# A change to a kernel

A Trainium2 kernel in raw Bass. Each change is traced through the code before it is run; then its result is given, and at the end why.

## The inputs

From the reference program:

~~~python
D_MODEL = 1024
BATCH = 1
SEQ = 256
DEPTH = 1
N_MIXERS = 4
EPS = 1e-6
CONV_WIDTH = 31
HGRN_EXPAND = 128
HGRN_HEADS = D_MODEL // HGRN_EXPAND
HGRN_CHUNK = 64
POOL_WINDOWS = (2, 4, 8, 16)
POOL_GROUPS = len(POOL_WINDOWS)
POOL_DIM = D_MODEL // POOL_GROUPS
SB_HEADS = 16
SB_HEAD_DIM = D_MODEL // SB_HEADS
SB_BLOCK = 128
MOE_GROUPS = 4
MOE_EXPERTS_PER_GROUP = 8
MOE_EXPERTS = MOE_GROUPS * MOE_EXPERTS_PER_GROUP
MOE_TOP_K = 2
MOE_HIDDEN = D_MODEL // 2
MOE_BLOCK = 128
DEPTH_2 = 2
N_A = DEPTH_2 // 2
N_B = DEPTH_2 - N_A
H_A = 16
NOPE_A = 64
ROPE_A = 32
V_A = 64
Q_LORA = 768
KV_LORA = 256
WIDTH_A = H_A * V_A
QBLOCK = 128
H_B = 16
HD_B = 64
WIDTH_B = H_B * HD_B
MOBA_BLOCK = 256
MOBA_TOPK = 3
QCHUNK = 8
THETA = 10000.0
LN_EPS = 1e-5
RMS_EPS = 1e-6
ALPHA = (2 * DEPTH_2) ** 0.25
BETA = (8 * DEPTH_2) ** (-0.25)
_drawn_inputs = setup_inputs
def setup_inputs(seed=0):
    out = dict(first_inputs(seed))
    for name, value in second_inputs(seed + 1).items():
        if name != "x":
            out[name + "_2"] = value
    return out
def setup_inputs(seed=0):
    import zlib
    import numpy as np
    out = dict(_drawn_inputs(seed))
    spreads = {}
    factors = {'ada_b': 3.007,
     'norm_mix_g': 5.403,
     'conv_b_in': 8.0,
     'conv_b_dw': 7.356,
     'conv_ln_g': 4.909,
     'conv_ln_b': 6.692,
     'moe_b_rg': 8.0,
     'moe_b_re': 8.0,
     'mla_q_norm_2': 8.0,
     'mla_kv_norm_2': 8.0}
    for name, (base, spread) in spreads.items():
        noise = np.random.default_rng([zlib.crc32(name.encode()), seed]).standard_normal(out[name].shape)
        drawn = base * np.exp(spread * noise) if base else spread * noise
        out[name] = __import__('jax').numpy.asarray(drawn.astype(out[name].dtype))
    for name, factor in factors.items():
        out[name] = (out[name] * factor).astype(out[name].dtype)
    return out
~~~

## The kernel

This version passes the check below. Parts that the changes do not touch are left out, as marked.

~~~python
from contextlib import ExitStack
import numpy as np
import concourse.bass as bass
from concourse import mybir
ALU = mybir.AluOpType
ACT = mybir.ActivationFunctionType
F32 = mybir.dt.float32
I32 = mybir.dt.int32
AX = mybir.AxisListType
P = 128
T = 256
NT = T // P
D = 1024
KD = D // P
TAPS = 31
EXPERTS = 32
GROUPS = 4
PER_GROUP = EXPERTS // GROUPS
CHOICES = GROUPS + EXPERTS
HIDDEN = 512
KF = HIDDEN // P
SLOTS_A = 2 * T
WIN = 64
PADDED = SLOTS_A + WIN
NOWHERE = SLOTS_A
BIG = 1e30
EPS = 1e-6
LN_EPS = 1e-5
ALPHA = 4 ** 0.25
HEADS = 16
NOPE, ROPE = 64, 32
QK = NOPE + ROPE
HD = 64
KQ = 768 // P
KKV = 256 // P
SCALE_A = QK ** -0.5
SCALE_B = HD ** -0.5
SLOT = 4096
RING = 9
RING_C = 7
BODY = 3
LOOPS = EXPERTS // BODY
PEELED = EXPERTS - LOOPS * BODY
PE_TAPS = (3, 3, 3, 3, 3, 3, 3, 5)
POOL_TAPS = (8, 8, 8, 8, 8, 8, 8, 6)
PRODUCTS = 3
LAST = KD - 1
PE_ORDER = (0, 1, 2, 3, 4, 5, LAST, 6)
DIAGS = 8
SPLIT = 640
ROWS_AT = 13
GATES_AT = 13
C_IDENT, C_ONES = 0, P
R_STRICT, R_IOTA = 0, P
R_IOTA32 = R_IOTA
R_IOTA2 = P + SLOTS_A
R_COLS = 2 * P + SLOTS_A
A_MASK, A_COS, A_SIN = 0, T, 2 * T
A_COLS = 3 * T
B_COLS = 2 * T
VECTORS = [("ada_b", 48), ("conv_b_in", 16), ("norm_mix_g", 8), ("norm_ffn_g", 8), ("final_g", 8),
           ("conv_b_dw", 8), ("conv_ln_g", 8), ("conv_ln_b", 8), ("c", 8), ("mla_q_norm_2", 6),
           ("mla_kv_norm_2", 2), ("ln_g_2", 16), ("ln_b_2", 16), ("conv_w_dw", TAPS * KD)]
COL = {}
_at = 0
for _name, _n in VECTORS:
    COL[_name] = _at
    _at += _n
PAR = _at
def two_blocks(nc, A, out):
    with ExitStack() as ctx:
        def sb(name, shape, dt=F32):
            return ctx.enter_context(nc.sbuf_tensor(name, shape, dt))
        sems = {}
        def sem(name):
            if name not in sems:
                sems[name] = ctx.enter_context(nc.semaphore(name))
            return sems[name]
        R0 = RING * SLOT
        R = R0 + KD * T
        arena = sb("arena", [P, R + 13312])
        consts = sb("consts", [P, 2 * P])
        par = sb("par", [P, PAR])
        mod = sb("mod", [P, 48])
        der = sb("der", [P, 40])
        brow = sb("brow", [1, GROUPS + EXPERTS])
        table = sb("table", [1, 4 * EXPERTS + 4], I32)
        ps = [ctx.enter_context(nc.psum_tensor(f"bank{i}", [P, 512], F32)) for i in range(8)]
        def area(off, k, n):
            return arena[:, off:off + k * n].rearrange("p (k n) -> p k n", k=k)
        ident = consts[:, C_IDENT:C_IDENT + P]
        ones = consts[:, C_ONES:C_ONES + P]
        def col(name, j=0):
            return par[:, COL[name] + j:COL[name] + j + 1]
        a1, a2 = der[:, 8:16], der[:, 16:24]
# ... lines 96 to 98 left out
        sq = area(R + 2048, KD, T)
# ... lines 100 to 145 left out
        turned = area((RING_C + 1) * SLOT + 2048, KD, T)
        x_rows = area(R, NT, D)
        affine = area((RING_C + 1) * SLOT, 4, D)
        stats = area(R + 12312, NT, 20)
        def slot(s, k=KD, n=512):
            return arena[:, s * SLOT:s * SLOT + k * n].rearrange("p (k n) -> p k n", k=k)
        use, fills, reads = {}, [0] * 8, [0] * 8
        def plan(name, b, readers=1, counted=1):
            use[name] = (b, fills[b], reads[b], reads[b] + readers)
            fills[b] += counted
            reads[b] += readers
        plan("ms1", 3)
        for i in range(4):
            plan(("ada", i), i % 2)
            plan(("mod", i), 2)
        for j in range(KD):
            plan(("glu_a", j), 2 * (j % 2))
            plan(("glu_g", j), 2 * (j % 2) + 1)
        for j in range(KD):
            plan(("conv", j), 4 + j % 4, counted=0)
        plan("late", 0, counted=0)
        for i, b in ((4, 1), (6, 2), (8, 3)):
            plan(("ada", i), b)
            plan(("mod", i), b)
        plan("mean1", 4, readers=0)
        plan("var1", 5)
        for j in range(KD):
            plan(("proj1", j), j % 4)
        plan("ms2", 7)
        plan(("ada", 10), 6)
        plan(("mod", 10), 6)
        plan("logit_rows", 4)
        plan("logit", 5)
        for t in range(NT):
            for half in range(2):
                plan(("h2tok", t, half), 2 * t + half)
        plan("rank", 4, 1)
        for j in range(KD):
            plan(("gather", j), j % 4)
        BEFORE_EXPERTS = list(reads)
        for n in range(4):
            plan(("acc", n), 4 + n, readers=2, counted=0)
        plan("ms3", 7)
# ... lines 189 to 203 left out
        for layer in (0, 1):
# ... lines 205 to 226 left out
            for t in range(NT):
                for half in range(2):
                    if layer == 0:
                        plan(("back", t, half), 4 + 2 * t + half, readers=4)
        def may_fill(pe, name):
            b, _, before, _ = use[name]
            if before:
                pe.wait_ge(sem(f"bank{b}_read"), before)
            return ps[b]
        def filled(eng, name):
            b, n, _, _ = use[name]
            eng.wait_ge(sem(f"bank{b}_full"), n + 1)
            return ps[b]
        def full(name):
            return sem(f"bank{use[name][0]}_full")
        def read(name):
            return sem(f"bank{use[name][0]}_read")
        def moved(eng, name):
            b, _, _, after = use[name]
            eng.wait_ge(sem(f"bank{b}_read"), after)
        def partly_moved(eng, name, n):
            b, _, before, _ = use[name]
            eng.wait_ge(sem(f"bank{b}_read"), before + n)
        def adds_before(m):
            j = next(c for c in range(KD) if m < sum(POOL_TAPS[:c + 1]))
            return m - j if m > sum(POOL_TAPS[:j]) else m - j + 1
        def adds_through(j):
            return sum(POOL_TAPS[:j + 1]) - (j + 1)
        def rows_of(i):
            return sq[:, 0:2, :].rearrange("p j n -> p (j n)") if i == 10 else ada_rows
        def whole(s, n=SLOT):
            return arena[:, s * SLOT:s * SLOT + n]
        chunks = []
        def chunk(name, s, parts, last):
            chunks.append((name, s, parts, last))
        order = [("ada", i) for i in range(4)] + [("glu", i) for i in range(4)] \
# ... lines 263 to 271 left out
        CHUNKS_A = len(chunks)
        assert CHUNKS_A % RING == 0
        def next_c():
            return (RING_C - 1 + len(chunks) - CHUNKS_A) % RING_C
# ... lines 276 to 301 left out
        for i, (name, s, parts, _) in enumerate(chunks):
            if i == CHUNKS_A:
                EXPERT_BASE = list(count)
# ... lines 305 to 309 left out
        def arrived(eng, name):
            eng.wait_ge(sem(f"slot{place[name]}"), landed[name])
            return place[name]
# ... lines 313 to 315 left out
        GU_BANK, Y_BANK, T_BANK = ps[0], ps[1], ps[2]
        ACC = ps[4:8]
        C_T = BODY
        expert_w = [A["w_expert_gate"], A["w_expert_up"], A["w_expert_down"]]
        def overflow(eng):
            eng.wait_ge(sem("table_ready"), 1)
            most = eng.value_load(table[0:1, EXPERTS:EXPERTS + 1], min_val=0, max_val=T)
            return most > WIN
        S_P1, S_P2, S_W1, S_W2 = 1000, 1002, 1004, 1006
        block = ctx.enter_context(nc.Block())
        @block.sync
        def _(sp):
            def load(i):
                _, s, parts, _ = chunks[i]
                for dst, src in parts:
                    sp.dma_start(dst, src).then_inc(sem(f"slot{s}"), 16)
            for i in range(CHUNKS_A):
                if i >= RING:
                    filled(sp, chunks[i - RING][3])
                if chunks[i][0] == ("ada", 3):
                    half = SLOT // 2
                    s = chunks[i][1]
                    sp.dma_start(whole(s, half), A["w_ada"][3][:, 0:half]).then_inc(sem("ada_half"), 16)
                    sp.dma_start(arena[:, s * SLOT + half:(s + 1) * SLOT], A["w_ada"][3][:, half:SLOT]) \
                        .then_inc(sem(f"slot{s}"), 16)
                else:
                    load(i)
                if chunks[i][0] == ("ada", 1):
                    sp.dma_start(arena[:, R0:R], A["x_columns"]).then_inc(sem("x_in"), 16)
            def load_matrix(e, b, m):
                s = 3 * b + m
                src = expert_w[m][bass.ds(e, 1)].rearrange("e p n -> p (e n)")
                sp.dma_start(whole(s), src).then_inc(sem(f"slot{s}"), 16)
            for e in range(BODY):
                for m in range(3):
                    filled(sp, chunks[CHUNKS_A - RING + 3 * e + m][3])
                    load_matrix(e, e, m)
            def refill(e, b, freed_gate_up, freed_down):
                sp.wait_ge(gu_full, freed_gate_up)
                load_matrix(e + BODY, b, 0)
                load_matrix(e + BODY, b, 1)
                if freed_down is not None:
                    sp.wait_ge(y_full, freed_down)
                    load_matrix(e + (BODY - 1), (b - 1) % BODY, 2)
            for b in range(BODY):
                refill(b, b, b + 1, b or None)
            with sp.Fori(1, LOOPS - 1) as it:
                for b in range(BODY):
                    refill(it * BODY + b, b, it * BODY + (b + 1), it * BODY + b)
# ... lines 365 to 369 left out
            with sp.If(overflow(sp)):
# ... lines 371 to 376 left out
                sp.wait_ge(sem("over_done"), 3 * EXPERTS + 1)
            for i in range(CHUNKS_A, len(chunks)):
                n = i - CHUNKS_A
                s = chunks[i][1]
                if n >= RING_C:
                    filled(sp, chunks[i - RING_C][3])
                elif s == RING_C - 1:
                    sp.wait_ge(gu_full, LOOPS * BODY)
# ... lines 385 to 400 left out
        def _(pool):
# ... lines 402 to 425 left out
            pool.wait_ge(sem("diag_used"), made)
            pool.wait_ge(sem("pool_added"), adds_through(LAST))
            pool.wait_ge(sem("h2_ready"), KD)
            pool.memset(xg[:, :, SLOTS_A:PADDED], 0.0).then_inc(sem("pad_ready"), 1)
# ... lines 430 to 466 left out
            def scale_probs(n):
                pool.wait_ge(sem("sum_inverse"), n + 1)
                b = n % 4
                pool.tensor_scalar(prob[:, b, 0:P], prob[:, b, 0:P], srec[:, b, 0:1], 0.0, ALU.mult, ALU.add)
                pool.tensor_scalar(prob[:, b, P:3 * P], prob[:, b, P:3 * P], srec[:, b, 1:2], 0.0,
                                   ALU.mult, ALU.add).then_inc(sem("probs_ready"), 1)
# ... lines 473 to 503 left out
        def _(act):
            act.dma_start(par[:, :], A["vectors"]).then_inc(sem("par_in"), 16)
            act.dma_start(consts[:, :], A["k_base"]).then_inc(sem("consts_in"), 16)
            act.dma_start(brow[:, :], A["router_bias"]).then_inc(sem("router_in"), 16)
            def norm_std(name, n, eps):
                bank = filled(act, name)
                to = std if name in ("ms1", "var1", "ms2") else std2
                act.activation(to, bank[:, 0:T], ACT.Sqrt, bias=eps, scale=1.0 / n).then_inc(read(name), 1)
            act.wait_ge(sem("par_in"), 16)
            act.activation(cact[:, :, :], par[:, COL["c"]:COL["c"] + 8].unsqueeze(2).broadcast_to((P, KD, 32)),
                           ACT.Silu).then_inc(sem("c_ready"), 1)
            act.wait_ge(sem("x_in"), 16)
            for j in range(KD):
                act.activation(sq[:, j, :], xT[:, j, :], ACT.Square).then_inc(sem("squared0"), 1)
            def ada_row(i, at, n):
                bank = filled(act, ("ada", i))
                act.activation(rows_of(i)[:, at * P:(at + n) * P], bank[:, 0:n * P], ACT.Copy) \
                    .then_inc(read(("ada", i)), 1)
            ada_row(0, 0, 1)
            act.wait_ge(sem("eps_ready"), 2)
            norm_std("ms1", D, eps6)
            for i in (1, 2):
                ada_row(i, i, 1)
            for i in range(4):
                if i == 3:
                    ada_row(3, 3, 1)
                act.wait_ge(sem("a1_ready"), i + 1)
                act.activation(h[:, 2 * i, :], h[:, 2 * i, :], ACT.Identity, bias=mod[:, 2 * i:2 * i + 1],
                               scale=a1[:, 2 * i:2 * i + 1]).then_inc(sem("h_even"), 1)
            def sigmoid(j):
                bank = filled(act, ("glu_g", j))
                if j >= 4:
                    moved(act, ("glu_a", j - 4))
                act.activation(sg[:, j % 4, :], bank[:, 0:T], ACT.Sigmoid, bias=col("conv_b_in", KD + j)) \
                    .then_inc(read(("glu_g", j)), 1)
            def convolved(j):
                act.wait_ge(sem("sums_used"), j + 1)
                bank = ps[use[("conv", j)][0]]
                act.activation(y[:, j, :], bank[:, 0:T], ACT.Copy).then_inc(read(("conv", j)), 1)
            made = [0]
            def products(j, first, last):
                moved(act, ("glu_a", j))
                for i in range(first, min(last, POOL_TAPS[j])):
                    w, m = PE_TAPS[j] + i, made[0]
                    if m >= PRODUCTS:
                        act.wait_ge(sem("pool_added"), adds_before(m - PRODUCTS))
                    act.activation(product[:, m % PRODUCTS, :], u[:, j, w:w + T], ACT.Copy,
                                   scale=col("conv_w_dw", w * KD + j)).then_inc(sem("product_ready"), 1)
                    made[0] += 1
            sigmoid(0)
            for j in range(KD):
                products(j, 0, 4)
                if j < KD - 1:
                    sigmoid(j + 1)
                products(j, 4, 8)
                if j >= 2 and j < KD - 1:
                    convolved(j - 2)
            ada_row(4, 0, 2)
            convolved(5)
            ada_row(6, 2, 2)
            convolved(6)
            act.wait_ge(sem("sums_used"), KD)
            bank = ps[use["late"][0]]
            act.activation(y[:, LAST, :], bank[:, 0:T], ACT.Copy).then_inc(read("late"), 1)
            for j in range(KD):
                act.wait_ge(sem("centred1"), j + 1)
                act.activation(sq[:, j, :], y[:, j, :], ACT.Square).then_inc(sem("squared1"), 1)
            norm_std("var1", D, eps6)
            filled(act, ("mod", 4))
            ada_row(8, 0, 2)
            for j in range(KD):
                act.wait_ge(sem("normed1"), j + 1)
                act.activation(h[:, j, :], y[:, j, :], ACT.Silu, bias=col("conv_ln_b", j)) \
                    .then_inc(sem("act_ready"), 1)
            for j in range(KD):
                moved(act, ("proj1", j))
                act.activation(sq[:, j, :], xT[:, j, :], ACT.Square).then_inc(sem("squared2"), 1)
                if j == 0:
                    act.dma_start(rc, A["k_route"]).then_inc(sem("route_in"), 16)
                    act.dma_start(arena[:, R + 8704:R + 8704 + KD * CHOICES], A["w_router"][0]) \
                        .then_inc(sem("router_in"), 16)
            norm_std("ms2", D, eps6)
            for j in range(KD):
                act.wait_ge(sem("h2_scaled"), j + 1)
                act.activation(h2[:, j, :], scaled[:, j, :], ACT.Identity, bias=mod[:, 24 + j:25 + j]) \
                    .then_inc(sem("h2_ready"), 1)
            for t in range(NT):
                for half in range(2):
                    name = ("h2tok", t, half)
                    bank = filled(act, name)
                    act.activation(h2_tok[:, t, half * 512:(half + 1) * 512], bank[:, :], ACT.Copy) \
                        .then_inc(read(name), 1)
            filled(act, ("mod", 6))
            ada_row(10, 2, 2)
            act.wait_ge(sem("group_shifted"), 1)
            act.activation(small[:, 80:88], small[:, 80:88], ACT.Exp).then_inc(sem("group_exp"), 1)
# ... lines 600 to 604 left out
            def silu(full_sem, n, done):
                act.wait_ge(full_sem, n)
                act.activation(silu_g, GU_BANK[WIN:2 * WIN, :], ACT.Silu).then_inc(done, 1)
            def move_turned(full_sem, n, b, done):
                act.wait_ge(full_sem, n)
                act.activation(turned_e[b], T_BANK[:, :], ACT.Copy).then_inc(done, 1)
# ... lines 611 to 685 left out
            def out_norm(layer):
                for t in range(NT):
                    act.wait_ge(sem("moments_ready"), NT * layer + t + 1)
                    act.activation(stats[:, t, 14:15], stats[:, t, 13:14], ACT.Sqrt, bias=eps5) \
                        .then_inc(sem("row_deviation"), 1)
            def turned_back(t):
                name = ("back", t, 0)
                bank = filled(act, name)
                for j in range(KD // 2):
                    act.activation(xT[:, j, t * P:(t + 1) * P], bank[:, j * P:(j + 1) * P], ACT.Identity,
                                   bias=col("ln_b_2", j), scale=col("ln_g_2", j)).then_inc(read(name), 1)
# ... lines 697 to 719 left out
        def _(pe):
            pe.sem_inc(t_full, C_T)
            pe.wait_ge(sem("consts_in"), 16)
            def total(name, src, tiles, ready):
                bank = may_fill(pe, name)
                for k in range(tiles):
                    ready(k)
                    mm = pe.matmul(bank[:, 0:T], ones, src[:, k, :], start=(k == 0), stop=(k == tiles - 1))
                mm.then_inc(full(name), 1)
            def project(name, w, lo, m, rhs, k0=0, n=T, at=0, part=0, tiles=KD, done=True, ready=None):
                bank = ps[use[name][0]]
                for k in range(tiles):
                    if ready:
                        ready(k)
                    mm = pe.matmul(bank[part:part + m, at:at + n], w[:, k, lo:lo + m], rhs[:, k0 + k, :],
                                   start=(k == 0), stop=(k == tiles - 1))
                if done:
                    mm.then_inc(full(name), 1)
            def ada(first, n):
                pe.wait_ge(sem("c_ready"), 1)
                bank = may_fill(pe, ("ada", first))
                for i in range(n):
                    if first == 3:
                        pe.wait_ge(sem("ada_half"), 16)
                        w = slot(place["ada", 3])
                    else:
                        w = slot(arrived(pe, ("ada", first + i)))
                    for k in range(KD):
                        if first == 3 and k == KD // 2:
                            arrived(pe, ("ada", 3))
                        for c in range(4):
                            mm = pe.matmul(bank[32 * c:32 * c + 32, i * P:(i + 1) * P], cact[:, k, :],
                                           w[:, k, c * P:(c + 1) * P], start=(k == 0), stop=(k == KD - 1),
                                           skip_group_check=True)
                mm.then_inc(full(("ada", first)), 1)
            def ada_columns(first, at, n, to):
                bank = may_fill(pe, ("mod", first))
                moved(pe, ("ada", first))
                for i in range(n):
                    mm = pe.transpose(bank[:, to + i * P:to + (i + 1) * P],
                                      rows_of(first)[:, (at + i) * P:(at + i + 1) * P], ident)
                mm.then_inc(full(("mod", first)), 1)
            for b in range(4, 8):
                pe.matmul(ps[b][:, 0:T], ones, consts[:, 0:T], start=True, stop=True).then_inc(sem("primed"), 1)
            ada(0, 1)
            ada(1, 1)
            ada_columns(0, 0, 1, 0)
            total("ms1", sq, KD, lambda k: pe.wait_ge(sem("squared0"), k + 1))
            ada(2, 1)
            ada_columns(1, 1, 1, 0)
            ada_columns(2, 2, 1, 0)
            ada(3, 1)
            ada_columns(3, 3, 1, 0)
            def glu(j):
                w = slot(arrived(pe, ("glu", j // 2)))
                may_fill(pe, ("glu_a", j))
                project(("glu_a", j), w, (j % 2) * P, P, h,
                        ready=(lambda k: pe.wait_ge(sem("h_odd" if k % 2 else "h_even"), k // 2 + 1))
                        if j == 0 else None)
                may_fill(pe, ("glu_g", j))
                project(("glu_g", j), w, 256 + (j % 2) * P, P, h)
            made = [0]
            def convolve(j):
                n = PE_TAPS[j]
                if j == LAST:
                    to = may_fill(pe, "late")[:, 0:T]
                else:
                    to = ps[use[("conv", j)][0]][:, 0:T]
                    pe.wait_ge(sem("chain_odd" if j % 2 else "chain_even"), j // 2 + 1)
                pe.wait_ge(sem("u_edge"), 1)
                moved(pe, ("glu_a", j))
                for w in range(n):
                    pe.wait_ge(sem("diag_ready"), made[0] + 1)
                    mm = pe.matmul(to, diag[:, made[0] % DIAGS, :], u[:, j, w:w + T],
                                   start=(j == LAST and w == 0), stop=False, skip_group_check=True)
                    mm.then_inc(sem("diag_used"), 1)
                    made[0] += 1
                if j < LAST:
                    add_sum(j)
            def add_sum(j):
                to = ps[use["late" if j == LAST else ("conv", j)][0]][:, 0:T]
                pe.wait_ge(sem("pool_added"), adds_through(j))
                pe.matmul(to, ident, pool_sum[:, j % 2, :], start=False, stop=True, skip_group_check=True) \
                    .then_inc(sem("sums_used"), 1)
            for j in range(4):
                glu(j)
            for j in range(4):
                convolve(j)
                glu(4 + j)
            convolve(4)
            ada(4, 2)
            convolve(5)
            ada_columns(4, 0, 2, 2 * P)
            ada(6, 2)
            convolve(LAST)
            ada_columns(6, 2, 2, 2 * P)
            convolve(6)
            add_sum(LAST)
            total("mean1", y, KD, lambda k: moved(pe, ("conv", k)))
            total("var1", sq, KD, lambda k: pe.wait_ge(sem("squared1"), k + 1))
            ada(8, 2)
            ada_columns(8, 0, 2, 2 * P)
            for n in range(2):
                w = slot(arrived(pe, ("proj1", n)))
                for j in range(4 * n, 4 * n + 4):
                    may_fill(pe, ("proj1", j))
                    project(("proj1", j), w, (j % 4) * P, P, h,
                            ready=(lambda k: pe.wait_ge(sem("act_ready"), k + 1)) if j == 0 else None)
            total("ms2", sq, KD, lambda k: pe.wait_ge(sem("squared2"), k + 1))
            pe.wait_ge(sem("router_in"), 32)
            bank = may_fill(pe, "logit_rows")
            for k in range(KD):
                pe.wait_ge(sem("h2_ready"), k + 1)
                pe.matmul(bank[0:CHOICES, 0:T], wr[:, k, :], h2[:, k, :], start=(k == 0), stop=False)
            for t in range(NT):
                mm = pe.matmul(bank[0:CHOICES, t * P:(t + 1) * P], brow[0:1, :], ones[0:1, :],
                               start=False, stop=(t == NT - 1))
            mm.then_inc(full("logit_rows"), 1)
            def token_major(t, half):
                name = ("h2tok", t, half)
                bank = may_fill(pe, name)
                for j in range(4):
                    mm = pe.transpose(bank[:, j * P:(j + 1) * P], h2[:, 4 * half + j, t * P:(t + 1) * P], ident)
                mm.then_inc(full(name), 1)
            token_major(0, 0)
            bank = may_fill(pe, "logit")
            moved(pe, "logit_rows")
            for t in range(NT):
                mm = pe.transpose(bank[:, t * 64:t * 64 + CHOICES], logit_rows[:, t * P:(t + 1) * P],
                                  ident[0:CHOICES, 0:CHOICES])
            mm.then_inc(full("logit"), 1)
            token_major(0, 1)
            token_major(1, 0)
            token_major(1, 1)
            ada(10, 2)
            ada_columns(10, 2, 2, 2 * P)
            pe.wait_ge(sem("chosen"), 1)
            pe.wait_ge(sem("route_in"), 16)
            bank = may_fill(pe, "rank")
            strict = rc[:, R_STRICT:R_STRICT + P]
            picked = small[:, 384:448].rearrange("p (t e) -> p t e", t=NT)
            pe.matmul(bank[:, 0:32], strict, picked[:, 0, :], start=True, stop=True)
            pe.matmul(bank[:, 32:64], ones, picked[:, 0, :], start=True, stop=False)
            pe.matmul(bank[:, 32:64], strict, picked[:, 1, :], start=False, stop=True)
            pe.matmul(bank[:, 64:96], ones, picked[:, 0, :], start=True, stop=False)
            pe.matmul(bank[:, 64:96], ones, picked[:, 1, :], start=False, stop=True).then_inc(full("rank"), 1)
            for j in range(KD):
                name = ("gather", j)
                bank = may_fill(pe, name)
                for t in range(NT):
                    pe.wait_ge(sem("sel_ready"), t + 1)
                    moved(pe, ("h2tok", t, j // 4))
                    mm = pe.matmul(bank[:, :], h2_tok[:, t, j * P:(j + 1) * P], sel[:, t, :],
                                   start=(t == 0), stop=(t == NT - 1))
                mm.then_inc(full(name), 1)
            for b in range(8):
                if BEFORE_EXPERTS[b]:
                    pe.wait_ge(sem(f"bank{b}_read"), BEFORE_EXPERTS[b])
            def gate_up(b, wu, wg):
                for k in range(KD):
                    for half, w in ((0, wu), (1, wg)):
                        mm = pe.matmul(GU_BANK[half * WIN:(half + 1) * WIN, :], xw[b][:, k, :], w[:, k, :],
                                       start=(k == 0), stop=(k == KD - 1), skip_group_check=True)
                return mm
            def turn(b):
                for t in range(NT):
                    lo = KF * WIN + t * P
                    pe.transpose(T_BANK[:, lo:lo + P], weighted[b][:, t, :], ident)
                for f in range(KF):
                    mm = pe.transpose(T_BANK[:, f * WIN:(f + 1) * WIN], hid[:, f * P:(f + 1) * P],
                                      ident[0:WIN, 0:WIN])
                return mm
            def down(b, w):
                for f in range(KF):
                    for half in range(2):
                        mm = pe.matmul(Y_BANK[half * WIN:(half + 1) * WIN, :], hid_t[b][:, f, :],
                                       w[:, f, half * 512:(half + 1) * 512], start=(f == 0), stop=(f == KF - 1),
                                       skip_group_check=True)
                return mm
            def combine(b, first=False):
                for j in range(4):
                    for half in range(2):
                        rows_ = slice(half * WIN, (half + 1) * WIN)
                        mm = pe.matmul(ACC[2 * half + j // 2][:, (j % 2) * T:(j % 2 + 1) * T],
                                       y_e[rows_, j * P:(j + 1) * P], comb[b][rows_, :],
                                       start=(first and j % 2 == 0), stop=False, skip_group_check=True)
                return mm
            def begin(e, b, uses, first=False):
                pe.wait_ge(win_ready, e + 1)
                pe.wait_ge(sem(f"slot{3 * b}"), uses(3 * b, 0))
                pe.wait_ge(sem(f"slot{3 * b + 1}"), uses(3 * b + 1, 0))
                if not first:
                    pe.wait_ge(hid_ready, e)
                gate_up(b, slot(3 * b + 1), slot(3 * b)).then_inc(gu_full, 1)
            def finish(e, b, uses, second=False, third=False):
                b1, b2 = (b - 1) % BODY, (b - 2) % BODY
                pe.wait_ge(hid_ready, e)
                turn(b1).then_inc(t_full, 1)
                if not second:
                    pe.wait_ge(y_moved, e - 1)
                    combine(b2, first=third)
                pe.wait_ge(sem(f"slot{3 * b1 + 2}"), uses(3 * b1 + 2, -1 if b == 0 else 0))
                pe.wait_ge(t_moved, e)
                down(b1, slot(3 * b1 + 2, KF, D)).then_inc(y_full, 1)
            def last_uses(s, back):
                return (LOOPS + 1 + back) * 16 + EXPERT_BASE[s]
# ... lines 926 to 941 left out
            with pe.If(more):
                with pe.Fori(0, EXPERTS) as e:
                    pe.wait_ge(sem("over_in"), e * 48 + 48)
                    for r in range(3):
# ... lines 946 to 953 left out
                        combine(0).then_inc(sem("over_done"), 1)
            total("ms3", sq2, KD, lambda k: pe.wait_ge(sem("squared3"), k + 1))
            for n in range(2):
                w = slot(arrived(pe, ("cq", n)))
                for j in range(4 * n, 4 * n + 4):
                    may_fill(pe, ("cq", j))
                    project(("cq", j), w, (j % 4) * P, P, xT,
                            ready=(lambda k: pe.wait_ge(sem("x_normed"), k + 1)) if j == 0 else None)
            total("msq", sq2, KQ, lambda k: pe.wait_ge(sem("squared5"), k + 1))
            bank = may_fill(pe, "mskv")
            for k in range(KKV):
                pe.wait_ge(sem("squared5"), KQ + k + 1)
                mm = pe.matmul(bank[:, 0:T], ones, sq2[:, KQ + k, :], start=(k == 0), stop=(k == KKV - 1))
            mm.then_inc(full("mskv"), 1)
            pe.wait_ge(sem("wrope_in"), 16)
            may_fill(pe, "krope")
# ... lines 970 to 976 left out
            for t in range(NT):
                for n in range(2):
                    name = ("v1", t, n)
                    bank = may_fill(pe, name)
                    for k in range(KKV):
                        pe.wait_ge(sem("latent_ready"), KQ + k + 1)
                        mm = pe.matmul(bank[:, :].rearrange("p (h c) -> p h c", c=HD), cq[:, KQ + k, t * P:(t + 1) * P], wv[:, k, 8 * n:8 * n + 8, NOPE:P],
                                       start=(k == 0), stop=(k == KKV - 1))
                    mm.then_inc(full(name), 1)
            def pairs(name, w, heads, lo, rhs, k0, tiles):
                bank = may_fill(pe, name)
                for c in range(2):
                    for k in range(tiles):
                        for half in range(2):
                            mm = pe.matmul(bank[half * NOPE:(half + 1) * NOPE, c * T:(c + 1) * T],
                                           w[:, k, heads + 2 * c + half, lo:lo + NOPE], rhs[:, k0 + k, :],
                                           start=(k == 0), stop=(k == tiles - 1), skip_group_check=True)
                mm.then_inc(full(name), 1)
            for g in range(HEADS // 4):
                pairs(("kn", g), wv, 4 * g, 0, cq, KQ, KKV)
            for g in range(HEADS // 4):
# ... lines 998 to 1001 left out
                for k in range(KQ):
                    for c in range(4):
                        mm = pe.matmul(bank[ROPE * c:ROPE * (c + 1), 0:T], w[:, k, c, NOPE:QK], cq[:, k, :],
                                       start=(k == 0), stop=(k == KQ - 1), skip_group_check=True)
                mm.then_inc(full(name), 1)
            def more_gates(layer, w, i):
                tile = i // 3
                name = ("gates", layer, tile // 2)
                bank = may_fill(pe, name) if i % 6 == 0 else ps[use[name][0]]
                for k in range(3 * (i % 3), min(3 * (i % 3) + 3, KD)):
                    mm = pe.matmul(bank[:, (tile % 2) * T:(tile % 2 + 1) * T], w[:, k, tile * P:(tile + 1) * P],
                                   xT[:, k, :], start=(k == 0), stop=(k == KD - 1), skip_group_check=True)
                if i % 6 == 5:
                    mm.then_inc(full(name), 1)
            def attention(layer, q_of, k_of, ready, w):
                for i in range(HEADS + 3):
                    if i < HEADS:
# ... lines 1019 to 1023 left out
                        pe.matmul(bank[:, P:3 * P], q[:, P:T], k[:, 0:T], start=True, stop=True) \
                            .then_inc(full(name), 1)
                    if i < 12:
                        more_gates(layer, w, i)
                    if 0 <= i - 2 < HEADS:
# ... lines 1029 to 1032 left out
                        for c in range(3):
                            mm = pe.transpose(bank[:, c * P:(c + 1) * P], prob[:, n % 4, c * P:(c + 1) * P], ident)
                        mm.then_inc(full(name), 1)
                    if i >= 3:
                        n = i - 3
# ... lines 1038 to 1045 left out
                        if n % 2:
                            mm.then_inc(full(name), 1)
                    if layer == 0 and 0 <= i - ROWS_AT < 2 * NT:
                        t, half = divmod(i - ROWS_AT, 2)
                        name = ("rows", t, half)
                        bank = may_fill(pe, name)
                        for j in range(4):
                            mm = pe.transpose(bank[:, j * P:(j + 1) * P], xT[:, 4 * half + j, t * P:(t + 1) * P], ident)
                        mm.then_inc(full(name), 1)
            def out_layer(layer):
                ws = [slot(arrived(pe, ("wo", layer, half))) for half in range(2)]
                for t in range(NT):
                    for half in range(2):
                        name = ("out", layer, t, half)
                        bank = may_fill(pe, name)
                        for k in range(KD):
                            if t == half == 0:
                                moved(pe, ("o", layer, k))
                            mm = pe.matmul(bank[:, :], o[:, k, t * P:(t + 1) * P], ws[half][:, k, :],
                                           start=(k == 0), stop=(k == KD - 1))
                        mm.then_inc(full(name), 1)
                        if layer == 0 and t == 1:
                            turn_back(half)
            def turn_back(t):
                pe.wait_ge(sem("row_normed"), t + 1)
                for half in range(2):
                    name = ("back", t, half)
                    bank = may_fill(pe, name)
                    for j in range(4):
                        mm = pe.transpose(bank[:, j * P:(j + 1) * P],
                                          x_rows[:, t, (4 * half + j) * P:(4 * half + j + 1) * P], ident)
                    mm.then_inc(full(name), 1)
            def ready_a(i):
                if i == 0:
                    pe.wait_ge(sem("krope_spread"), 1)
                    for g in range(HEADS // 4):
                        moved(pe, ("kn", g))
                    pe.wait_ge(sem("mla_in"), 16)
                    for t in range(NT):
                        for n in range(2):
                            moved(pe, ("v1", t, n))
                moved(pe, ("qn", i // 4))
                pe.wait_ge(sem("q_ready"), i // 4 + 1)
# ... lines 1089 to 1091 left out
            def layer_ready(k):
                for t in range(NT):
                    partly_moved(pe, ("back", t, k // 4), k % 4 + 1)
            for n, kind in enumerate(("kv", "in")):
# ... lines 1096 to 1101 left out
                if n == 0:
                    ws = [slot(arrived(pe, (kind, 2))), slot(arrived(pe, (kind, 3)))]
                    for t in range(NT):
                        for half in range(2):
                            name = ("v2", t, half)
                            bank = may_fill(pe, name)
                            for k in range(KD):
                                mm = pe.matmul(bank[:, :], xT[:, k, t * P:(t + 1) * P], ws[half][:, k, :],
                                               start=(k == 0), stop=(k == KD - 1))
                            mm.then_inc(full(name), 1)
                else:
                    w = slot(arrived(pe, (kind, 2)))
# ... lines 1114 to 1116 left out
            def ready_b(i):
                if i == 0:
                    for t in range(NT):
                        for n in range(2):
                            moved(pe, ("v2", t, n))
                pe.wait_ge(sem("turned"), KD + i // 2 + 1)
# ... lines 1123 to 1127 left out
        def _(dve):
            steps = [0]
            def then(ins):
                steps[0] += 1
                ins.then_inc(sem("vector_step"), 1)
                dve.wait_ge(sem("vector_step"), steps[0])
            rstd_count = [0]
            def inverse(name, parked):
                moved(dve, name)
                dve.reciprocal(parked, std if name in ("ms1", "var1", "ms2") else std2) \
                    .then_inc(sem("rstd_ready"), 1)
                rstd_count[0] += 1
                dve.wait_ge(sem("rstd_ready"), rstd_count[0])
                return parked
            def rstd_of(name):
                return inverse(name, ps[use[name][0]][:, T:2 * T])
# ... lines 1144 to 1151 left out
            def by_side(a, i):
                return a[:, 0:16].rearrange("p (s j) -> p s j", s=2)[:, :, 2 * i:2 * i + 2]
            for i in range(4):
                bank = filled(dve, ("mod", i))
                dve.tensor_tensor(by_side(mod, i),
                                  bank[:, 0:P].rearrange("p (s j n) -> p s j n", s=2, j=2)[:, :, :, 0],
                                  by_side(par, i), ALU.add).then_inc(read(("mod", i)), 1)
                moved(dve, ("mod", i))
                at = slice(2 * i, 2 * i + 2)
# ... lines 1161 to 1166 left out
                dve.tensor_scalar(h[:, j, :], h[:, j, :], a1[:, j:j + 1], mod[:, j:j + 1], ALU.mult, ALU.add) \
                    .then_inc(sem("h_odd"), 1)
            def modulation(i):
                bank = filled(dve, ("mod", i))
                dve.tensor_tensor(mod[:, 4 * i:4 * i + 8],
                                  bank[:, 2 * P:4 * P].rearrange("p (c n) -> p c n", c=8)[:, :, 0],
                                  par[:, 4 * i:4 * i + 8], ALU.add).then_inc(read(("mod", i)), 1)
                moved(dve, ("mod", i))
            def merge_glu(j):
                bank = filled(dve, ("glu_a", j))
                moved(dve, ("glu_g", j))
                dve.scalar_tensor_tensor(out=u[:, j, TAPS - 1:], in0=bank[:, 0:T], scalar=col("conv_b_in", j),
                                         in1=sg[:, j % 4, :], op0=ALU.add, op1=ALU.mult) \
                    .then_inc(read(("glu_a", j)), 1)
            taps_done = [0, 0]
            def tap(j, i):
                to, w, side = ps[use[("conv", j)][0]][:, 0:T], PE_TAPS[j] + POOL_TAPS[j] + i, j % 2
                done = sem("tap_odd" if side else "tap_even")
                if i == 0:
                    moved(dve, ("glu_a", j))
                    dve.wait_ge(sem("primed"), 4)
                    if j >= 4:
                        moved(dve, ("conv", j - 4))
                    ins = dve.tensor_scalar(to, u[:, j, w:w + T], col("conv_w_dw", w * KD + j), col("conv_b_dw", j),
                                            ALU.mult, ALU.add)
# ... lines 1192 to 1200 left out
            FIRST_TAPS = 10
# ... lines 1202 to 1206 left out
                    if j < KD:
                        tap(j, i)
                    if j and PE_TAPS[j - 1] + POOL_TAPS[j - 1] + FIRST_TAPS + i < TAPS:
                        tap(j - 1, FIRST_TAPS + i)
            moved(dve, "late")
            dve.wait_ge(sem("chain_odd"), LAST // 2 + 1)
            bank = ps[use[("conv", LAST)][0]]
            dve.tensor_tensor(y[:, LAST, :], bank[:, 0:T], y[:, LAST, :], ALU.add) \
                .then_inc(read(("conv", LAST)), 1)
            modulation(4)
            modulation(6)
            bank = filled(dve, "mean1")
            for j in range(KD):
                moved(dve, ("conv", j))
                dve.scalar_tensor_tensor(out=y[:, j, :], in0=bank[:, 0:T], scalar=-1.0 / D, in1=y[:, j, :],
                                         op0=ALU.mult, op1=ALU.add).then_inc(sem("centred1"), 1)
            dve.wait_ge(sem("centred1"), KD)
            rstd = rstd_of("var1")
            for j in range(KD):
                dve.scalar_tensor_tensor(out=y[:, j, :], in0=y[:, j, :], scalar=col("conv_ln_g", j), in1=rstd,
                                         op0=ALU.mult, op1=ALU.mult).then_inc(sem("normed1"), 1)
            modulation(8)
            then(dve.scalar_tensor_tensor(out=a2, in0=mod[:, 32:40], scalar=1.0,
                                          in1=par[:, COL["norm_ffn_g"]:COL["norm_ffn_g"] + 8],
                                          op0=ALU.add, op1=ALU.mult))
            for j in range(KD):
                bank = filled(dve, ("proj1", j))
                dve.scalar_tensor_tensor(out=xT[:, j, :], in0=bank[:, 0:T], scalar=mod[:, 16 + j:17 + j],
                                         in1=xT[:, j, :], op0=ALU.mult, op1=ALU.add) \
                    .then_inc(read(("proj1", j)), 1)
            rstd = rstd_of("ms2")
            for j in range(KD):
                moved(dve, ("proj1", j))
                dve.scalar_tensor_tensor(out=scaled[:, j, :], in0=xT[:, j, :], scalar=a2[:, j:j + 1], in1=rstd,
                                         op0=ALU.mult, op1=ALU.mult).then_inc(sem("h2_scaled"), 1)
            def tmp(at, n, e):
                return small[:, at:at + n * e].rearrange("p (t e) -> p t e", t=n)
            def wide(a, n):
                return a.unsqueeze(2).broadcast_to((P, NT, n))
            iota32 = rc[:, R_IOTA32:R_IOTA32 + EXPERTS]
            bank = filled(dve, "logit_rows")
            dve.tensor_copy(logit_rows, bank[0:CHOICES, 0:T]).then_inc(read("logit_rows"), 1)
            bank = filled(dve, "logit")
            dve.wait_ge(sem("route_in"), 16)
            logit = tmp(0, NT, CHOICES)
            dve.tensor_copy(logit, bank[:, 0:128].rearrange("p (t e) -> p t e", t=NT)[:, :, 0:CHOICES]) \
                .then_inc(read("logit"), 1)
            moved(dve, "logit")
            gmax, m1, m2, mn = small[:, 72:74], small[:, 74:76], small[:, 76:78], small[:, 78:80]
            def first_max(values, n, most, flags, cand, picked):
                then(dve.tensor_reduce(most, values, AX.X, ALU.max))
                then(dve.tensor_tensor(flags, values, wide(most, n), ALU.is_equal))
                for t in range(NT):
                    ins = dve.scalar_tensor_tensor(out=cand[:, t, :], in0=flags[:, t, :], scalar=-64.0,
                                                   in1=iota32[:, 0:n], op0=ALU.mult, op1=ALU.add)
                    if t < NT - 1:
                        ins.then_inc(sem("first_half"), 1)
                        first[0] += 1
                then(ins)
                dve.wait_ge(sem("first_half"), first[0])
                then(dve.tensor_reduce(mn, cand, AX.X, ALU.min))
                then(dve.tensor_tensor(picked, cand, wide(mn, n), ALU.is_equal))
            first = [0]
            flags, cand = tmp(128, NT, 32), tmp(192, NT, 32)
            oh1, oh2, picked, em = tmp(256, NT, 32), tmp(320, NT, 32), tmp(384, NT, 32), tmp(448, NT, 32)
# ... lines 1272 to 1345 left out
            def gated(done):
                dve.tensor_tensor(hid, GU_BANK[0:WIN, :], silu_g, ALU.mult).then_inc(done, 1)
            def move_result(done):
                dve.tensor_copy(y_e, Y_BANK[:, :]).then_inc(done, 1)
# ... lines 1350 to 1453 left out
            def merge(layer, p):
                name = ("o", layer, p)
                bank = filled(dve, name)
                moved(dve, ("gate", layer, p) if p < 4 else ("gates", layer, (p - 4) // 2))
                dve.tensor_tensor(o[:, p, :], bank[:, 0:T], gate[:, p, :], ALU.mult).then_inc(read(name), 1)
# ... lines 1459 to 1518 left out
def tiles(w, n):
    k = w.shape[0] // P
    return w.reshape(k, P, w.shape[1] // n, n).transpose(2, 1, 0, 3).reshape(-1, P, k * n)
# ... lines 1522 to 1524 left out
    ada = a["ada_w"][0]
    sides = ada[:, 0:2 * D].reshape(D, 2, 4, 2 * P).transpose(0, 2, 1, 3).reshape(D, 2 * D)
    ada = np.concatenate([sides, ada[:, 2 * D:]], 1)
# ... lines 1528 to 1553 left out
def shape_constants():
# ... lines 1555 to 1560 left out
    def tables(dim):
        inv = np.float32(10000.0) ** (-np.arange(0, dim, 2, dtype=np.float32) / np.float32(dim))
        ang = np.arange(T, dtype=np.float32)[None, :] * inv.astype(np.float32)[:, None]
        ang = np.concatenate([ang, ang], 0)
        return np.cos(ang), np.sin(ang)
# ... lines 1566 to 1569 left out
    mla[:, A_COS:A_COS + T] = np.tile(cos, (P // ROPE, 1))
    mla[:, A_SIN:A_SIN + T] = np.tile(sin * sign, (P // ROPE, 1))
    cos, sin = tables(HD)
    away = np.where(np.arange(HD) < HD // 2, 1.0, -1.0)[:, None]
    moba = np.concatenate([np.tile(cos, (2, 1)), np.tile(sin * away, (2, 1))], 1)
    return {"k_base": base, "k_route": route, "k_mla": mla, "k_moba": moba}
def kernel(**inputs):
# ... lines 1577 to 1583 left out
    for name, a in given.items():
        arrays[f"in_{name}"] = a
        A[name] = nc.dram_tensor(f"in_{name}", a.shape, mybir.dt.from_np(a.dtype), kind="ExternalInput").ap()
    out = nc.dram_tensor("out_0", (1, T, D), F32, kind="ExternalOutput").ap()
# ... lines 1588 to 1591 left out
~~~

## The check

Each version is built for the chip and then run in the instruction-level simulator with its race detector on. The run must end, and the outputs must be finite and agree with the reference within bounds. A version can fail by a data race, a semaphore race, a deadlock, NaN or inf, wrong values, a read of memory that it has not written, or a refusal by the build. The simulator fills memory that was never written with NaN and refuses most reads of bytes that still belong to an earlier tile.

## Change 1, to the kernel above

~~~diff
--- before.py
+++ after.py
@@ -45,7 +45,7 @@
 POOL_TAPS = (8, 8, 8, 8, 8, 8, 8, 6)
 PRODUCTS = 3
 LAST = KD - 1
-PE_ORDER = (0, 1, 2, 3, 4, 5, LAST, 6)
+PE_ORDER = (0, 1, 2, 3, 4, LAST, 5, 6)
 DIAGS = 8
 SPLIT = 640
 ROWS_AT = 13
@@ -164,7 +164,7 @@
         for j in range(KD):
             plan(("conv", j), 4 + j % 4, counted=0)
         plan("late", 0, counted=0)
-        for i, b in ((4, 1), (6, 2), (8, 3)):
+        for i, b in ((4, 1), (6, 2), (8, 6)):
             plan(("ada", i), b)
             plan(("mod", i), b)
         plan("mean1", 4, readers=0)
@@ -340,7 +340,7 @@
                         .then_inc(sem(f"slot{s}"), 16)
                 else:
                     load(i)
-                if chunks[i][0] == ("ada", 1):
+                if chunks[i][0] == ("ada", 0):
                     sp.dma_start(arena[:, R0:R], A["x_columns"]).then_inc(sem("x_in"), 16)
             def load_matrix(e, b, m):
                 s = 3 * b + m
@@ -552,15 +552,17 @@
                     made[0] += 1
             sigmoid(0)
             for j in range(KD):
-                products(j, 0, 4)
+                before = 4 if j < KD - 1 else 2
+                products(j, 0, before)
                 if j < KD - 1:
                     sigmoid(j + 1)
-                products(j, 4, 8)
+                else:
+                    ada_row(4, 0, 2)
+                products(j, before, 8)
                 if j >= 2 and j < KD - 1:
                     convolved(j - 2)
-            ada_row(4, 0, 2)
+            ada_row(6, 2, 2)
             convolved(5)
-            ada_row(6, 2, 2)
             convolved(6)
             act.wait_ge(sem("sums_used"), KD)
             bank = ps[use["late"][0]]
@@ -569,12 +571,12 @@
                 act.wait_ge(sem("centred1"), j + 1)
                 act.activation(sq[:, j, :], y[:, j, :], ACT.Square).then_inc(sem("squared1"), 1)
             norm_std("var1", D, eps6)
-            filled(act, ("mod", 4))
-            ada_row(8, 0, 2)
             for j in range(KD):
                 act.wait_ge(sem("normed1"), j + 1)
                 act.activation(h[:, j, :], y[:, j, :], ACT.Silu, bias=col("conv_ln_b", j)) \
                     .then_inc(sem("act_ready"), 1)
+            filled(act, ("mod", 4))
+            ada_row(8, 0, 2)
             for j in range(KD):
                 moved(act, ("proj1", j))
                 act.activation(sq[:, j, :], xT[:, j, :], ACT.Square).then_inc(sem("squared2"), 1)
@@ -762,9 +764,9 @@
             for b in range(4, 8):
                 pe.matmul(ps[b][:, 0:T], ones, consts[:, 0:T], start=True, stop=True).then_inc(sem("primed"), 1)
             ada(0, 1)
+            total("ms1", sq, KD, lambda k: pe.wait_ge(sem("squared0"), k + 1))
             ada(1, 1)
             ada_columns(0, 0, 1, 0)
-            total("ms1", sq, KD, lambda k: pe.wait_ge(sem("squared0"), k + 1))
             ada(2, 1)
             ada_columns(1, 1, 1, 0)
             ada_columns(2, 2, 1, 0)
@@ -806,25 +808,37 @@
             for j in range(4):
                 convolve(j)
                 glu(4 + j)
+            mean = use["mean1"][0]
+            def add_to_mean(first, last):
+                for k in range(first, last):
+                    moved(pe, ("conv", k))
+                    if k == 0:
+                        may_fill(pe, "mean1")
+                    mm = pe.matmul(ps[mean][:, 0:T], ones, y[:, k, :], start=(k == 0), stop=(k == KD - 1))
+                if last == KD:
+                    mm.then_inc(full("mean1"), 1)
             convolve(4)
             ada(4, 2)
-            convolve(5)
+            convolve(LAST)
             ada_columns(4, 0, 2, 2 * P)
             ada(6, 2)
-            convolve(LAST)
+            add_to_mean(0, 4)
+            convolve(5)
             ada_columns(6, 2, 2, 2 * P)
+            add_to_mean(4, 6)
             convolve(6)
             add_sum(LAST)
-            total("mean1", y, KD, lambda k: moved(pe, ("conv", k)))
+            add_to_mean(6, KD)
             total("var1", sq, KD, lambda k: pe.wait_ge(sem("squared1"), k + 1))
             ada(8, 2)
-            ada_columns(8, 0, 2, 2 * P)
             for n in range(2):
                 w = slot(arrived(pe, ("proj1", n)))
                 for j in range(4 * n, 4 * n + 4):
                     may_fill(pe, ("proj1", j))
                     project(("proj1", j), w, (j % 4) * P, P, h,
                             ready=(lambda k: pe.wait_ge(sem("act_ready"), k + 1)) if j == 0 else None)
+                if n == 0:
+                    ada_columns(8, 0, 2, 2 * P)
             total("ms2", sq, KD, lambda k: pe.wait_ge(sem("squared2"), k + 1))
             pe.wait_ge(sem("router_in"), 32)
             bank = may_fill(pe, "logit_rows")
@@ -1225,15 +1239,16 @@
             for j in range(KD):
                 dve.scalar_tensor_tensor(out=y[:, j, :], in0=y[:, j, :], scalar=col("conv_ln_g", j), in1=rstd,
                                          op0=ALU.mult, op1=ALU.mult).then_inc(sem("normed1"), 1)
-            modulation(8)
-            then(dve.scalar_tensor_tensor(out=a2, in0=mod[:, 32:40], scalar=1.0,
-                                          in1=par[:, COL["norm_ffn_g"]:COL["norm_ffn_g"] + 8],
-                                          op0=ALU.add, op1=ALU.mult))
             for j in range(KD):
                 bank = filled(dve, ("proj1", j))
                 dve.scalar_tensor_tensor(out=xT[:, j, :], in0=bank[:, 0:T], scalar=mod[:, 16 + j:17 + j],
                                          in1=xT[:, j, :], op0=ALU.mult, op1=ALU.add) \
                     .then_inc(read(("proj1", j)), 1)
+                if j == 4:
+                    modulation(8)
+                    then(dve.scalar_tensor_tensor(out=a2, in0=mod[:, 32:40], scalar=1.0,
+                                                  in1=par[:, COL["norm_ffn_g"]:COL["norm_ffn_g"] + 8],
+                                                  op0=ALU.add, op1=ALU.mult))
             rstd = rstd_of("ms2")
             for j in range(KD):
                 moved(dve, ("proj1", j))
~~~

### Trace

1. Hunks in order.
 - `PE_ORDER` swaps LAST and 5, which sets the order of the diagonals behind `diag_ready`.
 - `("ada", 8)` and `("mod", 8)` move from bank 3 to bank 6.
 - The `x_columns` DMA into `arena[:, R0:R]` is issued after `("ada", 0)`.
 - ACT: `ada_row(4)` moves inside the products of LAST, and `ada_row(6)` goes before `convolved(5)`.
 - ACT: `ada_row(8)` and its wait on `("mod", 4)` go after the Silu loop.
 - PE: `ms1` goes before `ada(1, 1)`.
 - PE: `convolve(LAST)` goes before `convolve(5)`, and mean1 is split into three calls.
 - PE: `ada_columns(8)` goes between the two halves of proj1.
 - DVE: `modulation(8)` and `a2` go after proj1 4.

2. x load. Slots end at `RING * SLOT`, which is R0, so the destination overlaps no slot, and no wait precedes the DMA in either place. ACT still waits `x_in` at 16. Closed.

3. ms1 earlier on PE. It waits `squared0` up to 8. ACT needs `par_in` and `x_in` before those squares, and no ada result, since `ada_row(0)` comes after them. Bank 3 has ms1 as its first fill. `ada(1, 1)` fills bank 1 and `ada_columns(0)` needs `ada_row(0)`, which needs only `ada(0, 1)`. No cycle.

4. Bank books. `plan` is evaluated in order, so the constants follow the move.
 - Bank 6 has two reads before ada 8 (conv 2, conv 6), three before mod 8, four before ada 10 and five before mod 10.
 - PE fills bank 6 in that order: ada 8, mod 8, ada 10, mod 10. The `filled` numbers 1 to 4 match.
 - Bank 3 before proj1 3 counts ms1 and glu_g 1, 3, 5, 7, which is 5.
 - `BEFORE_EXPERTS` is a copy of the same list.
 - `ada(8, 2)` writes columns 0:256 and its transposes 256:512, as it did in bank 3.

 Is anything live in bank 6 at ada 8? conv 6 has been read by ACT (`bank6_read` 2). The parked reciprocal of var1 is in bank 5 and that of ms2 in bank 7. Nothing is live there.

5. convolve(LAST) early. `late` is bank 0, with reads before it from ada 0, ada 2 and glu_a 0, 2, 4, 6, so the wait is 6. `moved(pe, ("glu_a", 7))` needs merge 7, which needs `sigmoid(7)`. ACT issues that at j = 6 between `products(6, 0, 4)` and `products(6, 4, 8)`. Those first products are m = 48 to 51. The last one waits `adds_before(48)` = 48 - 6 + 1 = 43, the first add of j = 6, which needs `pool_sum[0]` free from `add_sum(4)`. PE issues `add_sum(4)` inside `convolve(4)`, before `convolve(LAST)`. That path is free.

6. Could diagonals block it? Indices are now 15 to 19 for LAST, 20 to 22 for 5 and 23 to 25 for 6. With `DIAGS` = 8, diagonal 19 needs 12 uses, 22 needs 15 and 25 needs 18. The first fifteen uses end with `convolve(4)`. Diagonals 23 to 25 now need uses from LAST, where before they needed uses from 5. If Pool makes diagonal 23 ahead of the first add of j = 6, a cycle would arise through `sigmoid(7)`. Pool's interleaving is in the left-out lines, so this stays an unseen risk and not a finding.

7. ACT in LAST's products. m = 56 and 57 wait `adds_before(53)` = 47 and `adds_before(54)` = 48, adds of j = 6. Then `ada_row(4)` waits `ada(4, 2)`, which PE issues right after `convolve(4)`. It needs bank 1 at 6 reads, the last being `sigmoid(6)`. m = 58 waits 49. m = 59 waits `adds_before(56)` = 50, the first add of LAST, which needs `pool_sum[1]` free and so `add_sum(5)`. PE reaches `convolve(5)` after:
 - `convolve(LAST)`;
 - `ada_columns(4)`, whose `ada_row(4)` is already issued;
 - `ada(6, 2)`, bank 2 at 8 reads, closed by merge 7;
 - `add_to_mean(0, 4)`.

 Nothing there waits on m = 59. With `ada_row(4)` after all of LAST's products, PE would stall at `ada_columns(4)`; the split at 2 avoids that.

8. mean1. k = 0 waits bank 4 at 1 through `moved` and at 2 through `may_fill`, so conv 0 and conv 4 are both read. `convolved(4)` is issued at ACT j = 6 and needs `sums_used` 5, from `add_sum(4)`. k = 1 to 3 wait convolved 1 to 3, issued by j = 5. So bank 4 is free when `start=True` clears its bits, and no later conv returns to it: conv 5, 6, 7 use banks 5, 6, 7. Matmuls between the pieces write banks 0, 1, 2, 5 and 6, which are other zero regions. k = 7 has `stop=True` and increments `full("mean1")` once.

9. The middle and the end. `add_to_mean(4, 6)` waits bank 5 at 2, from `convolved(5)`, which ACT issues after `ada_row(6)`. `convolve(5)` has already raised `sums_used` to 6. `ada_columns(6)` waits `ada_row(6)`, which follows LAST's products; their adds are released by `convolve(5)`, earlier on PE. `convolve(6)` then gives 7 and `add_sum(LAST)` gives 8, so the waits in `convolved` still meet the intended sums. `add_to_mean(6, KD)` waits conv 6 from ACT and conv 7 from DVE, whose add follows `late` being read. All y columns are complete before PE reads them, and DVE centres y in place only after mean1 is full.

10. Late accumulation. Between LAST's five matmuls and `add_sum(LAST)`, nothing fills bank 0; its next user is proj1 0, whose plan counts the read of late. Per the Trainium skill's PSUM page, `first_mm` clears only its own bank's bits, so the partial sum in bank 0 survives.

11. ada rows. `ada_row(8, 0, 2)` overwrites columns 0:256 after waiting `("mod", 4)` full, so the transposes of ada 4 are done. `ada_row(6, 2, 2)` overwrites 256:512 last read by the transposes of ada 2 and 3, issued long before `ada(6)` on PE. The skill's TensorE page says matmuls complete in program order, so the wait on ada 6 covers them.

12. proj1. ACT finishes the Silu work without needing mod 8, then does `ada_row(8)`. PE's `ada_columns(8)` waits that and then issues proj1 4 to 7, whose banks were released by DVE on proj1 0 to 3. DVE handles proj1 4 and waits mod 8, which PE transposed before proj1 4. There is no cycle. proj1 reads `mod[:, 16:24]`, written by `modulation(4)`; `a2` is first needed by `scaled`, after `then` has waited.

13. A lifetime question. ACT issues the `rc` and `w_router` DMAs after proj1 0 is read, while PE may not yet have transposed `ada_rows`. The old order put the transpose first. If `ada_rows` overlaps those destinations, this would race. Its address is left out, as is that of `rc`; `w_router` goes to R + 8704 for 288 columns. No printed line shows an overlap, though `rows_of(10)` using sq hints at a later reuse of the region.

14. Weighing. Printed semaphores, banks and buffer orders all close. The riskiest new access is mean1 opening bank 4 early, closed by `may_fill(pe, "mean1")` waiting for two reads. Residual risks are Pool's unseen diagonal interleaving and the unseen address of `ada_rows`. The forecast is a pass.

Verdict before the run: it passes the check (chance of passing: 71 in 100).

### Result

The version passed the check.

## Why change 1 passed

A near version deadlocked:

~~~text
DeadlockException: Deadlock detected!
simulate(): machine quiescent with 7 timeline(s) still parked — deadlock:
  Core 0: PE waits for ACT, ACT waits for PL, PL waits for PE.
  The program has branches, so an instruction said to be still to come may never run.
  Core 0: PE is stuck at I-2131 (EventSemaphore, just before kernel.py:760): bank1_read (Sem144) is 6 and must be >= 7. ACT I-1134 (Activation, kernel.py:520) would add 1, but comes 1 instruction after I-1132, where ACT is stuck; 44 more instructions would add to it.
[cut]
~~~

From that version to this one:

~~~diff
--- before.py
+++ after.py
@@ -553,10 +553,11 @@
             sigmoid(0)
             for j in range(KD):
-                products(j, 0, 4)
+                before = 4 if j < KD - 1 else 2
+                products(j, 0, before)
                 if j < KD - 1:
                     sigmoid(j + 1)
                 else:
                     ada_row(4, 0, 2)
-                products(j, 4, 8)
+                products(j, before, 8)
                 if j >= 2 and j < KD - 1:
                     convolved(j - 2)
~~~

The tightest place is ACT's work for `LAST`, whose products are m = 56 to 61. Product 59 waits `adds_before(56)` = 50. Since `adds_through(6)` is 49, this is LAST's first add. It goes into `pool_sum[1]`, which is free only after `add_sum(5)`. PE issues that inside `convolve(5)`, after `ada_columns(4, 0, 2, 2 * P)`, which waits for `ada_row(4, 0, 2)`.

`before = 4 if j < KD - 1 else 2` puts only products 56 and 57 ahead of that row copy. They wait for adds 47 and 48, both of j = 6, so PE gets its row and reaches `convolve(5)`.

The near version ran `products(j, 0, 4)` for LAST too, so product 59 stood before `ada_row(4, 0, 2)`. The message shows that ring: PE waits for ACT, ACT for PL, PL for PE. "bank1_read (Sem144) is 6 and must be >= 7" fits the two waits that open `ada_columns(4, 0, 2, 2 * P)`, `may_fill(pe, ("mod", first))` and then `moved(pe, ("ada", first))`, which both ask for 7: ada 1, ada 3 and four `glu_g` reads make 6, and the ada 4 copy makes 7. ACT's I-1132 is likely product 59, and I-1134 the row copy. Pool's wait is in left-out lines. The waits of ACT and PE are in the printed code; that Pool in turn waits for PE is confirmed by the message.

On a chip. No chip run of this version is shown, and a pass in the simulator leaves that open.

The trace in hindsight. Step 7 decided it: it found that product 59 needs add 50 and hence `add_sum(5)`, and that the split at 2 keeps ACT clear of it.

Step 8 is false in one count: "Matmuls between the pieces write banks 0, 1, 2, 5 and 6". They write 0, 2, 5 and 6; bank 1's ada 4 precedes `add_to_mean(0, 4)`. Its conclusion stands.

Steps 6 and 13 rested on left-out lines. The run settles both for the simulator: Pool's diagonals closed no ring, and no race was reported on the `rc` and `w_router` loads.

To carry over. When a copy that PE needs is moved into a run of products on another in-order queue, work out for each product ahead of it which add it waits for. Then check whether that add needs a PE step issued behind the copy.
